# A change to a kernel

A Trainium2 kernel in Tile. Each change is traced through the code before it is run; then its result is given, and at the end why.

## The inputs

From the reference program:

~~~python
D_MODEL = 1024
BATCH = 1
SEQ = 512
DEPTH = 1
HEAD_DIM = 64
N_DIFF_HEADS = (D_MODEL // 2) // (2 * HEAD_DIM)
N_DIL_HEADS = (D_MODEL // 2) // HEAD_DIM
DIFF_WIDTH = N_DIFF_HEADS * 2 * HEAD_DIM
DIL_WIDTH = N_DIL_HEADS * HEAD_DIM
MIX_WIDTH = DIFF_WIDTH + DIL_WIDTH
D_FF = 256 * ((8 * D_MODEL // 3 + 255) // 256)
DILATED_CONFIGS = ((128, 1), (512, 4), (2048, 16))
NUM_BUCKETS = 32
MAX_DISTANCE = 2048
N_BIAS_COLS = 2 * N_DIFF_HEADS + N_DIL_HEADS
Q_BLOCK = 128
EPS = 1e-6
kernel_name = 'hybrid_diffattn_dilated_macaron'
_drawn_inputs = setup_inputs
def setup_inputs(seed: int = 0) -> dict:
    key = jax.random.key(seed)
    ks = jax.random.split(key, 20)
    f32 = jnp.float32
    nrm = lambda k, shape, scale: jax.random.normal(k, shape, f32) * scale
    gain = lambda k, shape: 1.0 + 0.05 * jax.random.normal(k, shape, f32)
    return {
        'x': jax.random.normal(ks[0], (BATCH, SEQ, D_MODEL), f32),
        'ffn1_norm': gain(ks[1], (DEPTH, D_MODEL)),
        'ffn1_w_gate': nrm(ks[2], (DEPTH, D_MODEL, D_FF), D_MODEL ** -0.5),
        'ffn1_w_up': nrm(ks[3], (DEPTH, D_MODEL, D_FF), D_MODEL ** -0.5),
        'ffn1_w_down': nrm(ks[4], (DEPTH, D_FF, D_MODEL), D_FF ** -0.5),
        'mix_norm': gain(ks[5], (DEPTH, D_MODEL)),
        'w_in': nrm(ks[6], (DEPTH, D_MODEL, 3 * MIX_WIDTH), D_MODEL ** -0.5),
        'lambda_q1': nrm(ks[7], (DEPTH, HEAD_DIM), 0.1),
        'lambda_k1': nrm(ks[8], (DEPTH, HEAD_DIM), 0.1),
        'lambda_q2': nrm(ks[9], (DEPTH, HEAD_DIM), 0.1),
        'lambda_k2': nrm(ks[10], (DEPTH, HEAD_DIM), 0.1),
        'subln_gain': gain(ks[11], (DEPTH, 2 * HEAD_DIM)),
        'w_out': nrm(ks[12], (DEPTH, MIX_WIDTH, D_MODEL), MIX_WIDTH ** -0.5),
        'ffn2_norm': gain(ks[13], (DEPTH, D_MODEL)),
        'ffn2_w_gate': nrm(ks[14], (DEPTH, D_MODEL, D_FF), D_MODEL ** -0.5),
        'ffn2_w_up': nrm(ks[15], (DEPTH, D_MODEL, D_FF), D_MODEL ** -0.5),
        'ffn2_w_down': nrm(ks[16], (DEPTH, D_FF, D_MODEL), D_FF ** -0.5),
        'rel_bias': nrm(ks[17], (NUM_BUCKETS, N_BIAS_COLS), 0.3),
        'final_norm': gain(ks[18], (D_MODEL,)),
    }
def setup_inputs(seed=0):
    import zlib
    import numpy as np
    out = dict(_drawn_inputs(seed))
    spreads = {}
    factors = {'lambda_k1': 25.056,
     'lambda_q2': 27.944,
     'lambda_k2': 42.028,
     'ffn2_norm': 3.125,
     'lambda_q1': 8.0,
     'mix_norm': 3.91}
    for name, (base, spread) in spreads.items():
        noise = np.random.default_rng([zlib.crc32(name.encode()), seed]).standard_normal(out[name].shape)
        drawn = base * np.exp(spread * noise) if base else spread * noise
        out[name] = __import__('jax').numpy.asarray(drawn.astype(out[name].dtype))
    for name, factor in factors.items():
        out[name] = (out[name] * factor).astype(out[name].dtype)
    return out
~~~

## The kernel

This version passes the check below. Parts that the changes do not touch are left out, as marked.

~~~python
# ... lines 1 to 3 stand in the diff
import concourse.bacc as _bacc
import concourse.bass as bass
import concourse.tile as _tile
from concourse import mybir
from concourse._compat import with_exitstack
from concourse.bass_utils import run_bass_kernel_spmd as _run
from concourse.masks import make_identity
F32 = mybir.dt.float32
F32R = mybir.dt.float32r
# ... lines 13 to 16 left out
P = 128
S = 512
D = 1024
FF = 2816
KD = D // P
JF = FF // P
HD = 64
NQ = S // P
EPS = 1e-6
LAM0 = 0.8 - 0.6 * math.exp(-0.3 * 0)
NB = 32
MAXD = 2048
RL = 640
BIG = 1.0e30
LAM_MAX = 1.0e30
WARM = 7
# ... lines 33 to 53 stand in the diff
    def slot(i, nm, dt=F32):
        return sl.tile([P, S], dt, tag=f"slot{i}", name=nm)
    def mm_bank(nm):
        return pp.tile([P, S], F32, tag="mm", name=nm, bufs=4)
    cp.tile([P, 96], F32, tag="pad", name="pad")
    xh = [cp.tile([P, S], F32R, tag=f"xh{k}", name=f"xh{k}") for k in range(KD)]
    xl = [cp.tile([P, S], F32R, tag=f"xl{k}", name=f"xl{k}") for k in range(KD)]
    sq = cp.tile([P, S], F32, tag="sq", name="sq")
    ones_m = cp.tile([P, P], F32, tag="ones", name="ones_m")
    ident = cp.tile([P, P], F32, tag="ident", name="ident")
    x = [None] + [cp.tile([P, S], F32, tag=f"x{k}", name=f"x{k}")[:] for k in range(1, KD)]
# ... lines 65 to 81 stand in the diff
        T.matmul(po, wh, mh, start=first, stop=False, skip_group_check=on)
        T.matmul(po, wh, ml, start=False, stop=False, skip_group_check=on)
        T.matmul(po, wl, mh, start=False, stop=last, skip_group_check=on)
    def gain(norm, k):
        return sm[:, norm * KD + k:norm * KD + k + 1]
    def split_x(k, norm, h, l, both=False):
        g = gain(norm, k)
        if both:
            A.activation(h[:, :256], x[k][:, :256], AF.Copy, scale=g)
            V.tensor_scalar_mul(h[:, 256:], x[k][:, 256:], g)
        else:
            A.activation(h[:], x[k], AF.Copy, scale=g)
        V.scalar_tensor_tensor(l[:], x[k], g, h[:].bitcast(F32), op0=ALU.mult, op1=ALU.subtract)
# ... lines 95 to 97 left out
    def square_x(k):
        if k == 0:
            A.activation(sq[:], x[k], AF.Square)
        else:
            t = tp.tile([P, S], F32, tag="ob", name=f"sqt{k}")
            A.activation(t[:], x[k], AF.Square)
            G.tensor_tensor(sq[:], sq[:], t[:], op=ALU.add)
# ... lines 105 to 121 left out
    def rstd(nm, res):
        def means():
            ps = pp.tile([P, S], F32, tag="s", name=f"st_{nm}", bufs=2)
            for i in range(NQ):
                T.matmul(ps[:, i:i + 1], sq[:, i * P:(i + 1) * P], ones_d[:, 0:1],
                         start=True, stop=True)
            v = sp.tile([P, NQ], F32, tag="nv", name=f"nv_{nm}")
            V.tensor_scalar_add(v[:], ps[:, :NQ], EPS)
            y = rsqrt_small(v[:], NQ, nm)
            col = res["col"] = sp.tile([P, NQ], F32, tag="rcol", name=f"rcol_{nm}")
            V.tensor_copy(col[:], y)
            dg = res["dg"] = tp.tile([P, S], F32, tag="ptb", name=f"dg_{nm}")
            for i in range(NQ):
                V.tensor_scalar_mul(dg[:, i * P:(i + 1) * P], ident[:], col[:, i:i + 1])
        def spread():
            pb = pp.tile([P, S], F32, tag="s", name=f"bc_{nm}", bufs=2)
            T.matmul(pb[:], ones_m[:], res["dg"][:], start=True, stop=True)
# ... lines 139 to 145 stand in the diff
        def activated(j, t):
            h = ah[j] = slot(j, f"ah{nm}{j}", F32R)
            l = al[j] = slot(JF + j, f"al{nm}{j}", F32R)
            A.copy(h[:], t[:])
            V.tensor_tensor(l[:], t[:], h[:].bitcast(F32), op=ALU.subtract)
        def gate(j, pg, pu):
            t1 = tp.tile([P, S], F32, tag="ptb", name=f"t1{nm}{j}")
            if j < n0:
                bc = res["bc"]
                V.tensor_tensor(t1[:], pg[:], bc[:], op=ALU.mult)
                A.activation(t1[:], t1[:], AF.Silu)
                t2 = tp.tile([P, S], F32, tag="ob", name=f"t2{nm}{j}")
# ... lines 158 to 163 left out
        def normed_x(p):
            for k in (2 * p, 2 * p + 1):
                n = slot(8 + k, f"nx{nm}{k}")
                nx.append(n)
                V.scalar_tensor_tensor(n[:], x[k], gain(norm, k), res["bc"][:],
                                       op0=ALU.mult, op1=ALU.mult)
# ... lines 170 to 176 stand in the diff
            tl.extend(t[:, :4 * HS] for t in rows)
            th.extend(more[:, 4 * p * HS:4 * (p + 1) * HS] for p in range(3))
            th.append([t[:, 4 * HS:] for t in rows])
        def normed_t(p):
            if p == 0:
# ... lines 182 to 191 stand in the diff
                    A.copy(th[p][:, c], t[:])
                    V.tensor_tensor(tl[p][:, c], t[:], th[p][:, c].bitcast(F32), op=ALU.subtract)
                else:
                    for q, u in enumerate((u0, u1)):
                        h = th[p][2 * i + q]
# ... lines 197 to 283 stand in the diff
            else:
                pg = mm_bank(f"pg{nm}{j}")
                pu = mm_bank(f"pu{nm}{j}")
            for hf in range(2):
                wh, wl = get_w(wgu[j, hf], f"gu{nm}{j}_{hf}")
                for kk in range(4):
                    k = hf * 4 + kk
                    for c, pt in ((0, pg), (1, pu)):
                        o = kk * 256 + c * P
                        mm3(pt[:], wh[:, o:o + P], wl[:, o:o + P], mv[0][k][:], mv[1][k][:],
                            k == 0, k == KD - 1)
                    if (j, k) in hooks:
# ... lines 296 to 326 stand in the diff
    one = sp.tile([P, 1], F32, tag="one", name="one", bufs=1)
    A.copy(one[:], ones_d[:])
    warm = pp.tile([P, S], F32, tag="s", name="warm", bufs=2)
    for i in range(WARM):
# ... lines 331 to 333 left out
    early = early_x("a")
    def add_square(k):
        V.tensor_tensor(sq[:], sq[:], sqts[k][:], op=ALU.add)
# ... lines 337 to 344 stand in the diff
                    nc.sync.dma_start(x0[:], xs)
                else:
                    nc.sync.dma_start(x[k], xT[(k - 1) * P:k * P, :])
# ... lines 348 to 360 left out
                for j in range(2):
                    for c in range(2):
                        o = kk * 512 + (2 * j + c) * P
                        mm3(heads[j][c][:], h[:, o:o + P], l[:, o:o + P],
                            early[0][k][:], early[1][k][:], k == 0, k == KD - 1)
        add_square(KD - 1)
# ... lines 367 to 379 stand in the diff
            T.matmul(pb[:16, :320], rb[:], oh[:, c0:c0 + 320], start=True, stop=True)
            V.tensor_tensor(bv[:, c0:c0 + 320], ac[:, c0:c0 + 320], pb[:16, :320],
                            op=ALU.subtract)
        nc.gpsimd.dma_start(dt_[:], bv)
# ... lines 384 to 386 left out
        nc.sync.dma_start(b[:], bass.AP(tensor=ap.tensor, offset=ap.offset,
                                        ap=[[1, P], [1, S]]))
        return b
# ... lines 390 to 399 stand in the diff
    V.tensor_tensor(lp, lt[:, 0:2, :], lt[:, 2:4, :], op=ALU.mult)
    ls = sp.tile([P, 2], F32, tag="lme", name="ls", bufs=1)
    V.reduce_sum(ls[:], lp, axis=AX.X)
# ... lines 403 to 423 left out
    at = {}
    def put(t, rank, f, *a):
        at.setdefault(t, []).append((rank, f, a))
    units, chunks = [], []
    held = {}
# ... lines 429 to 432 left out
    def load(n):
        if n < len(units) and n not in loaded:
            loaded[n] = load_w(*units[n])
            ready[n] = loaded[n][1:]
    def high(n, c):
        raw, h, l = loaded[n]
        A.copy(h[:, c:c + 512], raw[:, c:c + 512])
    def low(n, c):
        raw, h, l = loaded[n]
        V.tensor_tensor(l[:, c:c + 512], raw[:, c:c + 512], h[:, c:c + 512].bitcast(F32),
                        op=ALU.subtract)
    def prep(n, now=False):
# ... lines 445 to 460 left out
        st = {}
# ... lines 462 to 487 left out
        st = {}
# ... lines 489 to 548 left out
        st = {}
# ... lines 550 to 587 left out
            ptb = tp.tile([P, S], F32, tag="ptb", name=f"ptb{u}{m}{i}", bufs=2)
# ... lines 589 to 600 left out
            ob_ = tp.tile([P, S], F32, tag="ob", name=f"ob{u}")
# ... lines 602 to 614 left out
        def scale(a=0, b=NQ):
# ... lines 616 to 680 left out
        wh, wl = ready[wo_units[m]]
# ... lines 682 to 694 left out
    means, spread = rstd("n2", held)
# ... lines 696 to 702 left out
    with tc.manual_schedule(engines={mybir.EngineType.PE, mybir.EngineType.DVE,
                                     mybir.EngineType.Activation}):
# ... lines 705 to 728 left out
    early = early_x("b")
# ... lines 730 to 734 left out
    for m in range(WO, KD):
        if m > WO:
            prep(wo_units[m], True)
# ... lines 738 to 815 stand in the diff
    n = np.maximum(n, 0)
    ex = NB // 2
    nf = np.maximum(n, 1).astype(np.float32)
# ... lines 819 to 822 left out
def _shape_constants():
# ... lines 824 to 826 left out
    onehot = ((np.arange(NB)[:, None] == b[None, :]) & ok[None, :]).astype(np.float32)
    mult = ((d <= 128) * 1 + (d % 4 == 0) * 1 + (d % 16 == 0) * 1) * ok
    addc = np.zeros((16, RL), np.float32)
# ... lines 830 to 832 left out
def kernel(x, ffn1_norm, ffn1_w_gate, ffn1_w_up, ffn1_w_down, mix_norm, w_in,
# ... lines 834 to 836 left out
    def pair_tiles(l, r):
        n = l.shape[1] // P
        t = np.stack([a(l).reshape(2, 4, P, n, P), a(r).reshape(2, 4, P, n, P)], axis=0)
        return np.ascontiguousarray(t.transpose(4, 1, 3, 2, 0, 5)).reshape(n, 2, P, 1024)
    def col_tiles(w):
        k = w.shape[0] // P
# ... lines 843 to 852 stand in the diff
                              .transpose(0, 4, 1, 3, 2, 5)).reshape(4, 2, P, 1024)
    gcol = lambda g: a(g).reshape(KD, P).T
    smalls = np.concatenate([gcol(ffn1_norm), gcol(mix_norm), gcol(ffn2_norm), gcol(final_norm),
                             a(subln_gain).reshape(P, 1)], axis=1)
    lams = np.concatenate([a(lambda_q1), a(lambda_q2), a(lambda_k1), a(lambda_k2)], axis=1)
    xT = a(x[0]).T
    onehot, addc = _shape_constants()
    wgu1 = pair_tiles(a(ffn1_w_gate[0]), a(ffn1_w_up[0]))
    wf = wgu1[:2].reshape(2, 2, P, 2, 2, 256).transpose(1, 3, 2, 4, 0, 5).reshape(4, P, 1024)
    arrays = {
        "xs": np.ascontiguousarray(np.concatenate([xT[:P], smalls], axis=1)),
        "xT": np.ascontiguousarray(xT[P:]),
# ... lines 865 to 877 stand in the diff
        "addc": addc,
    }
    nc = _bacc.Bacc("TRN2", target_bir_lowering=False, num_devices=1,
                    dynamic_dma_scratch_size=4096)
    args = [nc.dram_tensor(n + "_dram", arrays[n].shape, mybir.dt.from_np(arrays[n].dtype),
                           kind="ExternalInput").ap() for n in _INS]
    args.append(nc.dram_tensor("out_0_dram", _OUT_SHAPE, F32, kind="ExternalOutput").ap())
# ... lines 885 to 888 left out
~~~

## The check

Each version is built for the chip and then run in the instruction-level simulator with its race detector on. The run must end, and the outputs must be finite and agree with the reference within bounds. A version can fail by a data race, a semaphore race, a deadlock, NaN or inf, wrong values, a read of memory that it has not written, or a refusal by the build. The simulator fills memory that was never written with NaN and refuses most reads of bytes that still belong to an earlier tile. Tile gives a tile its slot at its first write; tiles of one tag take their slots in the order in which the code first writes them, while other ready work may be reordered; a deadlock over slots is found when the kernel is built. The race detector takes semaphore waits and drains, with what follows from them, as order. Queue order serves between TensorE's matmuls and transposes, except in the row-tile case below; on another engine it does not order a compute instruction's write after an earlier compute instruction's read, whatever the distance. It also counts as data races, when nothing orders them, two engines on one PSUM bank and 32-partition quadrant, reads included; two matmuls from different row tiles of one tiling mode into one bank and quadrant; and two Pool instructions in which different Q7 cores both read or both write the same 16 partitions, the cores being counted from each operand's start partition. A wait on an engine's compute instruction covers its earlier compute instructions. Most reads of SBUF or PSUM bytes last written under another tensor's name are refused, padding included.

## Change 1, to the kernel above

~~~diff
--- before.py
+++ after.py
@@ -1,3 +1,4 @@
+import heapq
 import math
 from contextlib import ExitStack
 import numpy as np
@@ -33,21 +34,30 @@
 DIRECT = (0, 7)
 EARLY = (5, 3)
 PAIRED = (6, 4)
+PLAIN = 6
+SEVEN = (("a11", "w", "b11"), ("s3", "z", "t3"), ("s2", "x", "t2"), ("a12", "w", "b21"),
+         ("s1", "y", "t1"), ("a22", "x", "t4"), ("s4", "y", "b22"))
+LAST_SEVEN = SEVEN[:4] + (SEVEN[5], SEVEN[4], SEVEN[6])
+PAIR_SLOTS = ((6, 7, 16, 17, 18, 19, 20), (28, 29, 30, 31, 32, 33, 21),
+              (34, 35, 36, 37, 38, 39, 40), (41, 42, 12, 13, 43, 14, 15))
+GROUP_SUMS = (((8, 9), (10, 11), (8, 9), (10, 11)), ((8, 9), (10, 11), (0, 1), (2, 3)))
+STEP, PLAIN_STEP = 1410, 4080
 HS = S // 2
+ODD = 8
 F32_MAX = 3.4028234e38
 PSUM = bass.MemoryType.PSUM
 DRAM = bass.MemoryType.DRAM
 OFF = [0, 128, 384, 768]
 @with_exitstack
-def tile_macaron(ctx: ExitStack, tc, xs, xT, wf, wgu1, wst1, wd1, wqk, wv, wo, wgu2, wst2, wd2,
-                 lams, relb, onehot, addc, out):
+def tile_macaron(ctx: ExitStack, tc, xs, xT, wf, wgu1, wst1, wd1, wdg1, wqk, wv, wo, wgu2, wst2, wd2,
+                 wdg2, lams, relb, onehot, addc, out):
     nc = tc.nc
     V, A, G, T = nc.vector, nc.scalar, nc.gpsimd, nc.tensor
     ctx.enter_context(tc.manual_schedule(engines={mybir.EngineType.PE}))
     cp = ctx.enter_context(tc.tile_pool(name="cp", bufs=1))
     sl = ctx.enter_context(tc.tile_pool(name="sl", bufs=1))
+    tp = ctx.enter_context(tc.tile_pool(name="tp", bufs=2))
     wp = ctx.enter_context(tc.tile_pool(name="wp", bufs=3))
-    tp = ctx.enter_context(tc.tile_pool(name="tp", bufs=2))
     sp = ctx.enter_context(tc.tile_pool(name="sp", bufs=4))
     pp = ctx.enter_context(tc.tile_pool(name="pp", bufs=4, space=PSUM))
     dp = ctx.enter_context(tc.tile_pool(name="dp", bufs=1, space=DRAM))
@@ -65,17 +75,21 @@
     x0 = sp.tile([P, S + 4 * KD + 1], F32, tag="x0", name="x0", bufs=1)
     sm = x0[:, S:]
     x[0] = x0[:, :S]
-    def load_w(src, nm, n=1024):
+    w_all = wp.tile([P, 6 * 1024 + ODD], F32R, tag="w", name="w", bufs=1)
+    w_used = [0]
+    def w_place(shift=0):
+        o = w_used[0] % 3 * 1024 + shift
+        w_used[0] += 1
+        return w_all[:, o:o + 1024], w_all[:, 3072 + o:4096 + o]
+    def load_w(src, nm, n=1024, shift=0):
         raw = wp.tile([P, 1024], F32, tag="raw", name=f"raw_{nm}")
         nc.sync.dma_start(raw[:, :n], src)
-        h = wp.tile([P, 1024], F32R, tag="wh", name=f"wh_{nm}")
-        l = wp.tile([P, 1024], F32R, tag="wl", name=f"wl_{nm}")
-        return raw, h, l
+        return (raw, *w_place(shift))
     def split_w(raw, h, l, a, b):
         A.copy(h[:, a:b], raw[:, a:b])
         V.tensor_tensor(l[:, a:b], raw[:, a:b], h[:, a:b].bitcast(F32), op=ALU.subtract)
-    def get_w(src, nm, n=1024):
-        raw, h, l = load_w(src, nm, n)
+    def get_w(src, nm, n=1024, shift=0):
+        raw, h, l = load_w(src, nm, n, shift)
         split_w(raw, h, l, 0, n)
         return h, l
     def mm3(po, wh, wl, mh, ml, first, last, on=False):
@@ -139,7 +153,8 @@
             bc = res["bc"] = cp.tile([P, S], F32, tag="rbc", name=f"rbc_{nm}")
             V.tensor_copy(bc[:], pb[:])
         return means, spread
-    def ffn(wgu, wst, wd, n0, n1, norm, early, res, nm, hooks, first=None, last_halves=None):
+    def ffn(wgu, wst, wd, wdg, n0, n1, norm, early, res, nm, hooks, ended, first=None,
+            bias=None, last=None):
         eh, el = early
         ah, al, due = [None] * JF, [None] * JF, []
         nx, th, tl = [], [], []
@@ -170,7 +185,6 @@
                 A.copy(xh[k][:], n[:])
                 V.tensor_tensor(xl[k][:], n[:], xh[k][:].bitcast(F32), op=ALU.subtract)
         def t_places():
-            tp.tile([P, 8], F32, tag="odd", name=f"odd{nm}", bufs=1)
             rows = [tp.tile([P, 5 * HS], F32R, tag=f"pr{p % 2}", name=f"tt{nm}{p}")
                     for p in range(4)]
             more = tp.tile([P, 12 * HS], F32R, tag="tx", name=f"tx{nm}", bufs=1)
@@ -182,10 +196,12 @@
                 t_places()
             t0, t1 = nx[2 * p], nx[2 * p + 1]
             u0, u1 = slice(0, HS), slice(HS, S)
-            V.tensor_tensor(t0[:, u0], t0[:, u1], t0[:, u0], op=ALU.subtract)
+            V.tensor_tensor(t0[:, u0], t0[:, u0], t0[:, u1], op=ALU.subtract)
             V.tensor_tensor(t0[:, u1], t1[:, u1], t0[:, u1], op=ALU.subtract)
-            V.tensor_tensor(t1[:, u1], t1[:, u1], t0[:, u0], op=ALU.subtract)
-            V.tensor_tensor(t1[:, u0], t1[:, u0], t1[:, u1], op=ALU.subtract)
+            V.scalar_tensor_tensor(t1[:, u1], t1[:, u1], -1.0, t0[:, u0],
+                                   op0=ALU.mult, op1=ALU.subtract)
+            V.scalar_tensor_tensor(t1[:, u0], t1[:, u1], -1.0, t1[:, u0],
+                                   op0=ALU.mult, op1=ALU.subtract)
             for i, t in enumerate((t0, t1)):
                 c = slice(i * S, (i + 1) * S)
                 if p < 3:
@@ -197,87 +213,320 @@
                         A.copy(h, t[:, u])
                         V.tensor_tensor(tl[p][:, i * S + q * HS:i * S + (q + 1) * HS], t[:, u],
                                         h.bitcast(F32), op=ALU.subtract)
-        def block(k, half):
-            c = slice(half * HS, (half + 1) * HS)
-            return xh[k][:, c], xl[k][:, c]
-        def pair(j):
-            src = [wst[j + i - n1] for i in range(2)]
-            ups = [up(j + i, src[i][1]) for i in range(2)] if j == n1 else []
-            (r0, h0, l0), (r1, h1, l1) = [load_w(src[i][0], f"sg{nm}{j + i}") for i in range(2)]
-            u0, u1 = slice(0, 512), slice(512, 1024)
-            h2, l2, h3, l3 = [wp.tile([P, 1024], F32R, tag=t, name=f"{t}_{i}{nm}{j}")
-                              for i in (2, 3) for t in ("wh", "wl")]
-            s1 = tp.tile([P, S], F32, tag="ob", name=f"s1{nm}{j}")
-            s2 = tp.tile([P, S], F32, tag="ob", name=f"s2{nm}{j}")
-            def split(t, h, l):
-                A.copy(h, t)
-                V.tensor_tensor(l, t, h.bitcast(F32), op=ALU.subtract)
-                return h, l
-            a11 = split(r0[:, u0], h0[:, u0], l0[:, u0])
-            V.tensor_tensor(s1[:], r1[:, u0], r1[:, u1], op=ALU.add)
-            V.tensor_tensor(s2[:], s1[:], r0[:, u0], op=ALU.subtract)
-            w2 = split(s2[:], h0[:, u1], l0[:, u1])
-            w1 = split(s1[:], h1[:, u0], l1[:, u0])
-            V.tensor_tensor(r1[:, u0], r0[:, u0], r1[:, u0], op=ALU.subtract)
-            w3 = split(r1[:, u0], h1[:, u1], l1[:, u1])
-            a12 = split(r0[:, u1], h2[:, u0], l2[:, u0])
-            V.tensor_tensor(s2[:], r0[:, u1], s2[:], op=ALU.subtract)
-            a22 = split(r1[:, u1], h2[:, u1], l2[:, u1])
-            w4 = split(s2[:], h3[:, u0], l3[:, u0])
-            pa, pb, pc, pd = [mm_bank(f"p{c}{nm}{j}")[:, :HS] for c in "wxyz"]
-            def product(po, w, mv, first, last):
-                for p in range(4):
-                    o = slice(p * P, (p + 1) * P)
-                    mm3(po, w[0][:, o], w[1][:, o], *mv(p), first and p == 0, last and p == 3, not first)
-            def b(i, half):
-                return lambda p: block(2 * p + i, half)
-            def t(i):
-                c = slice(i * HS, (i + 1) * HS)
-                return lambda p: (th[p][i] if p == 3 else th[p][:, c], tl[p][:, c])
-            g0 = tp.tile([P, S], F32, tag="ptb", name=f"g0{nm}{j}")
-            g1 = tp.tile([P, S], F32, tag="ptb", name=f"g1{nm}{j}")
-            w = sq[:, :HS] if (j // 2) % 2 else sq[:, HS:]
-            left, right = slice(0, HS), slice(HS, S)
-            product(pa, a11, b(0, 0), True, True)
-            A.copy(w, pa)
-            product(pb, w2, t(3), True, True)
-            V.tensor_tensor(w, pb, w, op=ALU.add)
-            product(pc, w1, t(0), True, True)
-            product(pd, w3, t(1), True, True)
-            V.tensor_tensor(g1[:, right], pd, w, op=ALU.add)
-            V.tensor_tensor(g1[:, right], pc, g1[:, right], op=ALU.add)
-            product(pa, a12, b(1, 0), False, True)
-            A.activation(g0[:, left], pa, AF.Silu)
-            product(pd, a22, t(2), False, True)
-            V.tensor_tensor(g1[:, left], pd, w, op=ALU.add)
-            A.activation(g1[:], g1[:], AF.Silu)
-            product(pc, w4, b(1, 1), False, True)
-            V.tensor_tensor(g0[:, right], pc, w, op=ALU.add)
-            A.activation(g0[:, right], g0[:, right], AF.Silu)
-            for i, g in enumerate((g0, g1)):
-                pu = ups[i] if ups else up(j + i, src[i][1])
-                V.tensor_tensor(g[:], pu[:], g[:], op=ALU.mult)
-                activated(j + i, g)
-        def up(j, src):
-            wh, wl = get_w(src, f"su{nm}{j}")
-            pu = pp.tile([P, S], F32, tag="t", name=f"pu{nm}{j}", bufs=2)
+        def up(j):
+            wh, wl = up_w[j]
+            pu = ups[j] = pp.tile([P, S], F32, tag="t", name=f"pu{nm}{j}", bufs=2)
             for k in range(KD):
-                o = slice(k * P, (k + 1) * P)
+                o = k // 2 * P + k % 2 * 4 * P
+                o = slice(o, o + P)
                 mm3(pu[:], wh[:, o], wl[:, o], xh[k][:], xl[k][:], k == 0, k == KD - 1)
-                prepared(j, k)
-            return pu
+                yield k
+        def up_weights(j):
+            up_w[j] = get_w(wst[j - n1][1], f"su{nm}{j}")
+        ups, up_w = {}, {}
+        left, right = slice(0, HS), slice(HS, S)
+        units = [("g", n1)]
+        for j in range(n1 + 2, PLAIN + 8, 2):
+            units += [("g", j), ("u", j)]
+        units += [("p", m) for m in range(5)] + [("d", 0, m) for m in range(0, KD, 2)]
+        for j in range(PLAIN + 8, JF, 2):
+            units += [("g", j), ("u", j)]
+        units += [("p", m) for m in range(5, KD)] + [("d", 1, m) for m in range(0, KD, 2)]
+        ops, begin, starts, now = [], {}, [], 0
+        for u in units:
+            begin[u] = len(ops)
+            seven = LAST_SEVEN if last is not None and u == units[-1] else SEVEN
+            for o in (("p",),) if u[0] == "p" else seven:
+                ops.append((u, o))
+                starts.append(now)
+                now += PLAIN_STEP if u[0] == "p" else STEP
+        starts.append(now)
+        def rows(u):
+            if u[0] == "d":
+                return wdg[u[1], u[2]], wdg[u[1], u[2] + 1]
+            return [wst[u[1] + i - n1][int(u[0] == "u")] for i in range(2)]
+        def sum_slots(u):
+            if u[0] == "d":
+                return GROUP_SUMS[u[1]][u[2] // 2]
+            if u == units[0]:
+                return PAIR_SLOTS[0][:2]
+            if u[1] == PLAIN + 8:
+                return GROUP_SUMS[0][u[0] == "u"]
+            o = 2 if u[0] == "g" else 4
+            return PAIR_SLOTS[(u[1] - PLAIN) // 2 % 4][o:o + 2]
+        sums, raws, second, made, half, g, hs = {}, {}, {}, {}, [], {}, {}
+        def weight_sums(u):
+            r0, r1 = rows(u)
+            a11, a21, a22 = r0[:, :512], r1[:, :512], r1[:, 512:]
+            sums[u] = []
+            for i, (a, b) in enumerate(((a21, a22), (a11, a21))):
+                t = slot(sum_slots(u)[i], f"s{2 * i + 1}{nm}{'_'.join(map(str, u))}")
+                nc.sync.dma_start(t[:], a)
+                nc.gpsimd.dma_start(t[:], b, accum_op=ALU.add)
+                sums[u].append(t)
+        def load(u):
+            raws[u] = []
+            whole = [wd[u[1]]] if u[0] == "p" else [rows(u)[0], rows(u)[1][:, 512:]]
+            for a in whole:
+                t = wp.tile([P, 1024], F32, tag="raw", name=f"raw{len(raws[u])}{nm}{u[0]}")
+                nc.sync.dma_start(t[:, :a.shape[-1]], a)
+                raws[u].append(t)
+        def source(t):
+            u, o = ops[t]
+            r0 = raws[u][0]
+            if o[0] == "p":
+                return r0[:, :PLAIN * P]
+            return {"a11": r0[:, :512], "a12": r0[:, 512:], "a22": raws[u][-1][:, :512],
+                    "s1": sums[u][0][:], "s3": sums[u][1][:], "s2": second.get(u),
+                    "s4": second.get(u)}[o[0]]
+        def total(t):
+            u, o = ops[t]
+            r0 = raws[u][0]
+            if o[0] == "s2":
+                s2 = second[u] = tp.tile([P, S], F32, tag="ob", name=f"s2{nm}{t}")[:]
+                V.tensor_tensor(s2, sums[u][0][:], r0[:, :512], op=ALU.add)
+            else:
+                V.tensor_tensor(second[u], r0[:, 512:], second[u], op=ALU.add)
+        def high(t):
+            u, o = ops[t]
+            if o[0] == "p":
+                half.clear()
+                h, l = w_place()
+                made[t] = h[:, :PLAIN * P], l[:, :PLAIN * P]
+            else:
+                if not half:
+                    h, l = w_place(ODD)
+                    half.extend([(h[:, :512], l[:, :512]), (h[:, 512:], l[:, 512:])])
+                    if t and ops[t - 1][1][0] == "p":
+                        half.pop(0)
+                made[t] = half.pop(0)
+            A.copy(made[t][0], source(t))
+        def low(t):
+            h, l = made[t]
+            V.tensor_tensor(l, source(t), h.bitcast(F32), op=ALU.subtract)
+        def moving(u, block):
+            if u[0] == "d":
+                return [hs[PLAIN + 8 * u[1] + 2 * p][block] for p in range(4)]
+            if block[0] == "b":
+                k, c = int(block[1]) - 1, (left, right)[int(block[2]) - 1]
+                return [(xh[2 * p + k][:, c], xl[2 * p + k][:, c]) for p in range(4)]
+            i = ("t1", "t3", "t4", "t2").index(block)
+            c = slice(i * HS, (i + 1) * HS)
+            return [(th[p][i] if p == 3 else th[p][:, c], tl[p][:, c]) for p in range(4)]
+        events, count = [], [0]
+        def at(time, rank, f, *a):
+            count[0] += 1
+            heapq.heappush(events, (time, rank, count[0], f, a))
+        def put(time, f, *a):
+            at(time, 0, f, *a)
+        def run(until):
+            while events and events[0][0] <= until:
+                _, _, _, f, a = heapq.heappop(events)
+                f(*a)
+        def add(o, a, b):
+            V.tensor_tensor(o, a, b, op=ALU.add)
+        def mul(o, a, b):
+            V.tensor_tensor(o, a, b, op=ALU.mult)
+        def less(o, a, b):
+            V.tensor_tensor(o, a, b, op=ALU.subtract)
+        def stt(o, a, f, b, op1):
+            V.scalar_tensor_tensor(o, a, f, b, op0=ALU.mult, op1=op1)
+        def product(t):
+            u, o = ops[t]
+            h, l = made.pop(t)
+            if o[0] == "p":
+                m = u[1]
+                po = mm_bank(f"pd{nm}{m}")
+                for k in range(PLAIN):
+                    c = slice(k * P, (k + 1) * P)
+                    mm3(po[:], h[:, c], l[:, c], ah[k][:], al[k][:], k == 0, k == PLAIN - 1)
+                put(starts[t + 1], stt, x[m], po[:], 0.5, x[m], ALU.add)
+                return
+            if t == begin[u]:
+                made[u] = {}
+                for b, tag in zip("wxyz", bank_tags(u)):
+                    made[u][b] = pp.tile([P, S], F32, tag=tag, name=f"p{b}{u[0]}{nm}{t}",
+                                         bufs=4 if tag == "mm" else 2)[:, :HS]
+            banks = made[u]
+            seeded = o[0] not in ("a11", "s3")
+            for p, mv in enumerate(moving(u, o[2])):
+                c = slice(p * P, (p + 1) * P)
+                mm3(banks[o[1]], h[:, c], l[:, c], *mv, not seeded and p == 0, p == 3, seeded)
+            if o[0] == "a11":
+                put(starts[t + 1], A.copy, banks["x"], banks["w"])
+            elif o[0] == "s2":
+                put(starts[t + 1], A.copy, banks["y"], banks["x"])
+            elif u[0] == "d":
+                down_step(starts[t + 1], u, o[0], banks)
+            else:
+                pair_step(starts[t + 1], u, o[0], banks)
+        def bank_tags(u):
+            seq = [v for v in units if v[0] != "p"]
+            n = seq.index(u)
+            return ("mm",) * 4 if n == 0 or n % 2 else ("s", "t", "t", "s")
+        def pair_step(t, u, o, banks):
+            j = u[1]
+            pw, px, py, pz = (banks[b] for b in "wxyz")
+            p7 = (sq if u[0] == "u" else res["bc"])[:, left]
+            if o == "s3":
+                put(t, A.copy, p7, pz)
+            elif u[0] == "g":
+                if o == "a12":
+                    def first_block():
+                        g[j] = [tp.tile([P, S], F32, tag="ptb", name=f"g{r}{nm}{j}")
+                                for r in range(2)]
+                        A.activation(g[j][0][:, left], pw, AF.Silu)
+                    put(t, first_block)
+                    return
+                if o == "s2":
+                    return
+                g0, g1 = g[j]
+                if o == "s1":
+                    put(t, add, g1[:, right], py, p7)
+                elif o == "a22":
+                    put(t, add, g1[:, left], px, p7)
+                    put(t + STEP, lambda: A.activation(g1[:], g1[:], AF.Silu, scale=-1.0))
+                elif o == "s4":
+                    put(t, A.activation, g0[:, right], py, AF.Silu)
+                    if j == n1:
+                        for r in (1, 0):
+                            put(t + (2 - r) * STEP, mul, g[j][r][:], ups[j + r][:], g[j][r][:])
+                        kept(j, t + STEP, t + 2 * STEP, t + 2 * STEP)
+            else:
+                g0, g1 = g[j]
+                if o == "a12":
+                    put(t, mul, g0[:, left], pw, g0[:, left])
+                elif o == "s1":
+                    put(t, add, sq[:, right], py, p7)
+                elif o == "a22":
+                    put(t, add, sq[:, left], px, p7)
+                    put(t, stt, g1[:], sq[:], -1.0, g1[:], ALU.mult)
+                elif o == "s4":
+                    put(t, mul, g0[:, right], py, g0[:, right])
+                    kept(j, t - STEP, t - 3 * STEP, t)
+        def kept(j, t1, t0, t2):
+            g0, g1 = g[j]
+            def cast(o, a):
+                A.copy(o, a)
+            def rest(o, a, h):
+                V.tensor_tensor(o, a, h.bitcast(F32), op=ALU.subtract)
+            def parts(t, h, l, a):
+                put(t, cast, h, a)
+                put(t + STEP, rest, l, a, h)
+            if j < PLAIN:
+                for r, t in ((1, t1), (0, t2)):
+                    h = ah[j + r] = slot(j + r, f"ah{nm}{j + r}", F32R)
+                    l = al[j + r] = slot(JF + j + r, f"al{nm}{j + r}", F32R)
+                    parts(t + STEP, h[:], l[:], g[j][r][:])
+                return
+            places = [lambda n=n, i=i: slot(i, f"h{n}{nm}{j}", F32R)
+                      for n, i in enumerate(PAIR_SLOTS[(j - PLAIN) // 2 % 4])]
+            t = {}
+            def b11():
+                t["b"] = places[0]()
+                A.copy(t["b"][:, left], g0[:, left])
+            def b2():
+                t["h2"] = places[1]()
+                A.copy(t["h2"][:], g1[:])
+            def b2_rest():
+                t["l2"] = places[2]()
+                rest(t["l2"][:], g1[:], t["h2"][:])
+            def t0_parts():
+                t["h0"] = places[3]()
+                A.copy(t["h0"][:], g0[:])
+            def t0_rest():
+                t["l0"] = places[4]()
+                rest(t["l0"][:], g0[:], t["h0"][:])
+            def t1_parts():
+                t["h1"] = places[5]()
+                A.copy(t["h1"][:], g1[:])
+            def t1_rest():
+                t["l1"] = places[6]()
+                rest(t["l1"][:], g1[:], t["h1"][:])
+                b = hs[j] = {"b11": (t["b"][:, left], t["b"][:, right])}
+                for n, i, c in (("b21", 2, left), ("b22", 2, right), ("t1", 0, left),
+                                ("t3", 0, right), ("t4", 1, left), ("t2", 1, right)):
+                    b[n] = t[f"h{i}"][:, c], t[f"l{i}"][:, c]
+            put(t0 + STEP, b11)
+            put(t0 + 2 * STEP, lambda: rest(t["b"][:, right], g0[:, left], t["b"][:, left]))
+            put(t1 + STEP, b2)
+            n = max(t1, t2) + STEP
+            put(n, b2_rest)
+            put(n, less, g0[:, left], g0[:, left], g0[:, right])
+            put(n, less, g0[:, right], g1[:, right], g0[:, right])
+            put(n + STEP, t0_parts)
+            put(n + STEP, stt, g1[:, right], g1[:, right], -1.0, g0[:, left], ALU.subtract)
+            put(n + STEP, stt, g1[:, left], g1[:, right], -1.0, g1[:, left], ALU.subtract)
+            put(n + 2 * STEP, t0_rest)
+            put(n + 2 * STEP, t1_parts)
+            put(n + 3 * STEP, t1_rest)
+        def down_step(t, u, o, banks):
+            _, group, m = u
+            pw, px, py, pz = (banks[b] for b in "wxyz")
+            p7 = res["bc"][:, left]
+            x0_, x1_ = x[m], x[m + 1]
+            if o == "s3":
+                put(t, A.copy, p7, pz)
+                for c in (left, right):
+                    put(t + STEP, stt, x1_[:, c], p7, -0.5, x1_[:, c], ALU.add)
+            elif o == "a12":
+                put(t, stt, x0_[:, left], pw, 0.5, x0_[:, left], ALU.add)
+            elif o == "s1":
+                put(t, stt, x1_[:, right], py, -0.5, x1_[:, right], ALU.add)
+            elif o == "a22":
+                put(t, stt, x1_[:, left], px, -0.5, x1_[:, left], ALU.add)
+            else:
+                put(t, stt, x0_[:, right], py, 0.5, x0_[:, right], ALU.add)
+            if last is not None and u == units[-1]:
+                last(t, o, put)
+            elif group == 1 and o in ("a22", "s4"):
+                ended(m + (o == "a22"), t, put)
+        def pipeline():
+            seen = {}
+            for t, (u, o) in enumerate(ops):
+                if o[0] == "p":
+                    at(starts[t] - 2 * PLAIN_STEP, 1, load, u)
+                    at(starts[t] - 2 * STEP, 3, high, t)
+                    at(starts[t] - STEP, 2.5, low, t)
+                else:
+                    if t == begin[u]:
+                        if u != units[0]:
+                            time, s0 = starts[t] - 14 * STEP, sum_slots(u)
+                            if s0 in seen:
+                                time = max(time, starts[begin[seen[s0]] + 2])
+                            seen[s0] = u
+                            at(time, 1, weight_sums, u)
+                        at(starts[t] - 7 * STEP, 1.5, load, u)
+                    if o[0] in ("s2", "s4"):
+                        at(starts[t] - 5 * STEP, 2, total, t)
+                    at(starts[t] - 4 * STEP, 3, high, t)
+                    at(starts[t] - 3 * STEP, 2.5, low, t)
+                at(starts[t], 4, product, t)
+            if bias is not None:
+                at(starts[begin["p", 5]], 5, bias[0])
+                at(starts[begin["d", 1, 0] + 2], 5, bias[1])
+            up_weights(n1 + 1)
+            for i in range(2):
+                for k in up(n1 + i):
+                    prepared(n1 + i, k)
+                    run((8 * i + k - 15) * 680)
+            run(1 << 40)
         j0 = 0
         if first is not None:
             j0 = 2
             due += first
         prepare = {(n0 - 2 + p // 2, 1 + p % 2 * 4): (normed_x, p) for p in range(4)}
         prepare.update({(n0, 3): (normed_t, 0), (n0, 7): (normed_t, 1),
-                        (n0 + 1, 3): (normed_t, 2), (n0 + 2, 3): (normed_t, 3)})
+                        (n0 + 1, 3): (normed_t, 2), (n0 + 2, 0): (normed_t, 3)})
         def prepared(j, k):
             if (j, k) in prepare:
                 f, p = prepare[j, k]
                 f(p)
+        order = ExitStack()
         for j in range(j0, n1):
+            if j == n0:
+                order.enter_context(tc.manual_schedule(engines={mybir.EngineType.SP,
+                                                                mybir.EngineType.Pool}))
             mv = (eh, el) if j < n0 else (xh, xl)
             if j == 2 and first is not None:
                 pg, pu = [pp.tile([P, S], F32, tag="t", name=f"p{c}{nm}2", bufs=2) for c in "gu"]
@@ -296,31 +545,16 @@
                         hooks[j, k]()
                         while due and "bc" in res:
                             gate(*due.pop(0))
+                    if (j, k) == (n1 - 1, 5):
+                        up_weights(n1)
                     prepared(j, k)
+                    if (j, k) == (n0, 0):
+                        weight_sums(units[0])
             due.append((j, pg, pu))
             while due and "bc" in res:
                 gate(*due.pop(0))
-        for j in range(n1, JF, 2):
-            pair(j)
-        for m in range(KD):
-            if m == 1 and "down" in hooks:
-                hooks["down"]()
-            if m == KD - 1 and last_halves is not None:
-                parts = [get_w(wd[m, :, c0 * P:min(JF, c0 + 8) * P], f"d{nm}{m}_{c0}",
-                               min(8, JF - c0) * P) for c0 in range(0, JF, 8)]
-                last_halves(parts, ah, al)
-                break
-            po = mm_bank(f"pd{nm}{m}")
-            for c0 in range(0, JF, 8):
-                n = min(8, JF - c0)
-                wh, wl = get_w(wd[m, :, c0 * P:(c0 + n) * P], f"d{nm}{m}_{c0}", n * P)
-                for kk in range(n):
-                    k = c0 + kk
-                    o = kk * P
-                    mm3(po[:], wh[:, o:o + P], wl[:, o:o + P], ah[k][:], al[k][:],
-                        k == 0, k == JF - 1)
-            V.scalar_tensor_tensor(x[m], po[:], 0.5, x[m], op0=ALU.mult, op1=ALU.add)
-            yield m
+        with order, tc.manual_schedule(engines={mybir.EngineType.DVE, mybir.EngineType.Activation}):
+            pipeline()
     G.memset(ones_m[:], 1.0)
     ones_d = sp.tile([P, 1], F32, tag="onesd", name="ones_d", bufs=1)
     G.memset(ones_d[:], 1.0 / D)
@@ -337,8 +571,7 @@
     with tc.manual_schedule(engines={mybir.EngineType.DVE, mybir.EngineType.Activation}):
         for t in range(4):
             raw = wp.tile([P, 1024], F32, tag="raw", name=f"raw_f{t}")
-            h = wp.tile([P, 1024], F32R, tag="wh", name=f"wh_f{t}")
-            l = wp.tile([P, 1024], F32R, tag="wl", name=f"wl_f{t}")
+            h, l = w_place()
             for kk in range(2):
                 k = 2 * t + kk
                 if k == 0:
@@ -367,13 +600,17 @@
     firsts = [(j, *heads[j]) for j in range(2)]
     make_identity(nc, ident)
     dt_ = dp.tile([16, RL], F32, name="bias_rows")
-    def bias_rows():
+    bias_in = []
+    def bias_load():
         oh = tp.tile([P, 1280], F32, tag="pr0", name="oh")[:NB, :RL]
         nc.gpsimd.dma_start(oh, onehot)
         rb = sp.tile([NB, 16], F32, tag="rb", name="rb", bufs=1)
         nc.gpsimd.dma_start(rb[:], relb)
         ac = tp.tile([P, 1280], F32, tag="pr1", name="ac")[:16, :RL]
         nc.gpsimd.dma_start(ac, addc)
+        bias_in.extend([oh, rb, ac])
+    def bias_rows():
+        oh, rb, ac = bias_in
         bv = tp.tile([P, 1280], F32, tag="pr0", name="bv")[:16, :RL]
         for c0 in (0, 320):
             pb = pp.tile([P, S], F32, tag="s", name=f"pbias{c0}", bufs=2)
@@ -390,10 +627,24 @@
     n1 = {}
     means, spread = rstd("n1", n1)
     means()
-    for m in ffn(wgu1, wst1, wd1, EARLY[0], PAIRED[0], 0, early, n1, "a",
-                 {(2, 2): spread, "down": bias_rows}, firsts):
-        split_x(m, 1, xh[m], xl[m])
-        square_x(m)
+    def squared(m, t, put):
+        if m == 0:
+            put(t + STEP, A.activation, sq[:], x[m], AF.Square)
+            return
+        sqt = {}
+        def square():
+            sqt[0] = tp.tile([P, S], F32, tag="ptb", name=f"sqd{m}")
+            A.activation(sqt[0][:], x[m], AF.Square)
+        put(t + STEP, square)
+        put(t + 2 * STEP, lambda: V.tensor_tensor(sq[:], sq[:], sqt[0][:], op=ALU.add))
+    def to_mixer(m, t, put):
+        g = gain(1, m)
+        put(t + STEP, lambda: A.activation(xh[m][:], x[m], AF.Copy, scale=g))
+        squared(m, t, put)
+        put(t + 2 * STEP, lambda: V.scalar_tensor_tensor(xl[m][:], x[m], g, xh[m][:].bitcast(F32),
+                                                  op0=ALU.mult, op1=ALU.subtract))
+    ffn(wgu1, wst1, wd1, wdg1, EARLY[0], PAIRED[0], 0, early, n1, "a", {(2, 2): spread}, to_mixer,
+        firsts, (bias_load, bias_rows))
     lt = tp.tile([P, S], F32, tag="ob", name="lt")[:, :4 * HD].rearrange("p (a d) -> p a d", a=4)
     nc.gpsimd.dma_start(lt.rearrange("p a d -> p (a d)"), lams.to_broadcast([P, 4 * HD]))
     lp = tp.tile([P, S], F32, tag="ob", name="lp")[:, :2 * HD].rearrange("p (a d) -> p a d", a=2)
@@ -738,78 +989,72 @@
         wo_ps[m] = mm_bank(f"pwo{m}")
         wo_mm(m, range(KD))
         wo_end(m)
-    m7 = KD - 1
     eps = sp.tile([P, 1], F32, tag="eps", name="eps", bufs=1)
     G.memset(eps[:], EPS)
-    def last_halves(parts, ah, al):
-        st = {}
-        def products(hh, ks):
-            if ks[0] == 0:
-                st["po", hh] = mm_bank(f"pdl{hh}")
-            c = slice(hh * HS, (hh + 1) * HS)
-            for k in ks:
-                wh, wl = parts[k // 8]
-                o = (k % 8) * P
-                mm3(st["po", hh][:, :HS], wh[:, o:o + P], wl[:, o:o + P], ah[k][:, c], al[k][:, c],
-                    k == 0, k == JF - 1)
-        def update(hh):
-            c = slice(hh * HS, (hh + 1) * HS)
-            V.scalar_tensor_tensor(x[m7][:, c], st["po", hh][:, :HS], 0.5, x[m7][:, c],
-                                   op0=ALU.mult, op1=ALU.add)
-            t = st["sq", hh] = tp.tile([P, S], F32, tag="ob", name=f"sql{hh}")
-            A.activation(t[:, :HS], x[m7][:, c], AF.Square)
-        def means(hh):
-            ps = pp.tile([P, S], F32, tag="s", name=f"st_n4{hh}", bufs=2)
-            n = NQ // 2
-            for i in range(n):
-                c = slice((hh * n + i) * P, (hh * n + i + 1) * P)
-                T.matmul(ps[:, i:i + 1], sq[:, c], ones_d[:, 0:1], start=True, stop=False)
-                T.matmul(ps[:, i:i + 1], st["sq", hh][:, i * P:(i + 1) * P], ones_d[:, 0:1],
-                         start=False, stop=True)
-            y = sp.tile([P, n], F32, tag="ly", name=f"ly{hh}")
-            t = sp.tile([P, n], F32, tag="lt", name=f"lt{hh}")
-            A.activation(y[:], ps[:, :n], AF.Sqrt, bias=eps[:])
-            V.reciprocal(y[:], y[:])
-            V.scalar_tensor_tensor(t[:], y[:], -0.5, y[:], op0=ALU.mult, op1=ALU.mult)
-            V.scalar_tensor_tensor(t[:], ps[:, :n], EPS, t[:], op0=ALU.add, op1=ALU.mult)
-            V.scalar_tensor_tensor(y[:], t[:], 1.5, y[:], op0=ALU.add, op1=ALU.mult)
-            dg = st["dg", hh] = tp.tile([P, S], F32, tag="ptb", name=f"dgl{hh}")
-            for i in range(n):
-                V.tensor_scalar_mul(dg[:, i * P:(i + 1) * P], ident[:], y[:, i:i + 1])
-        def spread(hh):
-            pb = pp.tile([P, S], F32, tag="t", name=f"bcl{hh}", bufs=2)
-            T.matmul(pb[:, :HS], ones_m[:], st["dg", hh][:, :HS], start=True, stop=True)
-            c = slice(hh * HS, (hh + 1) * HS)
-            for g2 in range(KD // 2):
-                y = cp.tile([P, S], F32, tag=f"xh{hh * 4 + g2}", name=f"y{hh}{g2}")
-                y2 = y[:].rearrange("p (m q) -> p m q", m=2)
-                for j in range(2):
-                    m = 2 * g2 + j
-                    V.scalar_tensor_tensor(y2[:, j, :], x[m][:, c], sm[:, 3 * KD + m:3 * KD + m + 1],
-                                           pb[:, :HS], op0=ALU.mult, op1=ALU.mult)
-                    if hh == 1 and g2 == KD // 2 - 1:
-                        nc.sync.dma_start(out[m * P:(m + 1) * P, c], y2[:, j, :])
-                if hh == 0 or g2 < KD // 2 - 1:
-                    nc.sync.dma_start(
-                        out[2 * g2 * P:(2 * g2 + 2) * P, c].rearrange("(m p) q -> p m q", p=P), y2)
-        root = sp.tile([P, 1], F32, tag="root", name="root", bufs=1)
-        A.activation(root[:], sq[:, :1], AF.Sqrt)
-        products(0, range(JF))
-        update(0)
-        products(1, range(0, 5))
-        means(0)
-        products(1, range(5, 11))
-        spread(0)
-        products(1, range(11, JF))
-        update(1)
-        means(1)
-        spread(1)
+    root = sp.tile([P, 1], F32, tag="root", name="root", bufs=1)
+    fin = {}
+    def last(t, o, put):
+        left, right = slice(0, HS), slice(HS, S)
+        if o == "s3":
+            fin["sq"] = [slot(4 + i, f"sql{i}") for i in range(2)]
+        q6, q7 = fin["sq"]
+        for name, n, q, c in (("a12", KD - 2, q6, left), ("a22", KD - 1, q7, left),
+                              ("s1", KD - 1, q7, right), ("s4", KD - 2, q6, right)):
+            if o == name:
+                put(t, A.activation, q[:, c], x[n][:, c], AF.Square)
+        if o == "s3":
+            put(t, A.activation, root[:], eps[:], AF.Sqrt)
+        elif o == "s1":
+            put(t, final_means, 0)
+        elif o == "s4":
+            put(t, final_end)
+    def final_means(hh):
+        ps = pp.tile([P, S], F32, tag="mm", name=f"st_n4{hh}", bufs=4)
+        n = NQ // 2
+        for i in range(n):
+            c = slice((hh * n + i) * P, (hh * n + i + 1) * P)
+            for q, src in enumerate((sq, *fin["sq"])):
+                T.matmul(ps[:, i:i + 1], src[:, c], ones_d[:, 0:1], start=q == 0, stop=q == 2)
+        y = sp.tile([P, n], F32, tag="ly", name=f"ly{hh}")
+        t = sp.tile([P, n], F32, tag="lt", name=f"lt{hh}")
+        A.activation(y[:], ps[:, :n], AF.Sqrt, bias=eps[:])
+        V.reciprocal(y[:], y[:])
+        V.scalar_tensor_tensor(t[:], y[:], -0.5, y[:], op0=ALU.mult, op1=ALU.mult)
+        V.scalar_tensor_tensor(t[:], ps[:, :n], EPS, t[:], op0=ALU.add, op1=ALU.mult)
+        V.scalar_tensor_tensor(y[:], t[:], 1.5, y[:], op0=ALU.add, op1=ALU.mult)
+        dg = fin["dg", hh] = tp.tile([P, S], F32, tag="ptb", name=f"dgl{hh}")
+        for i in range(n):
+            V.tensor_scalar_mul(dg[:, i * P:(i + 1) * P], ident[:], y[:, i:i + 1])
+    def final_spread(hh):
+        pb = fin["pb", hh] = pp.tile([P, S], F32, tag="mm", name=f"bcl{hh}", bufs=4)
+        T.matmul(pb[:, :HS], ones_m[:], fin["dg", hh][:, :HS], start=True, stop=True)
+    def final_out(hh, pairs):
+        c = slice(hh * HS, (hh + 1) * HS)
+        pb = fin["pb", hh]
+        for g2 in pairs:
+            y = cp.tile([P, S], F32, tag=f"xh{hh * 4 + g2}", name=f"y{hh}{g2}")
+            y2 = y[:].rearrange("p (m q) -> p m q", m=2)
+            for j in range(2):
+                m = 2 * g2 + j
+                V.scalar_tensor_tensor(y2[:, j, :], x[m][:, c], sm[:, 3 * KD + m:3 * KD + m + 1],
+                                       pb[:, :HS], op0=ALU.mult, op1=ALU.mult)
+                if hh == 1 and g2 == KD // 2 - 1:
+                    nc.sync.dma_start(out[m * P:(m + 1) * P, c], y2[:, j, :])
+            if hh == 0 or g2 < KD // 2 - 1:
+                nc.sync.dma_start(
+                    out[2 * g2 * P:(2 * g2 + 2) * P, c].rearrange("(m p) q -> p m q", p=P), y2)
+    def final_end():
+        final_spread(0)
+        final_out(0, range(1))
+        final_means(1)
+        final_out(0, range(1, 4))
+        final_spread(1)
+        final_out(1, range(4))
     n3 = {}
     means, spread = rstd("n3", n3)
-    for m in ffn(wgu2, wst2, wd2, EARLY[1], PAIRED[1], 2, early, n3, "b",
-                 {(0, 4): means, (0, 7): spread}, last_halves=last_halves):
-        square_x(m)
-_INS = ["xs", "xT", "wf", "wgu1", "wst1", "wd1", "wqk", "wv", "wo", "wgu2", "wst2", "wd2",
+    ffn(wgu2, wst2, wd2, wdg2, EARLY[1], PAIRED[1], 2, early, n3, "b",
+        {(0, 4): means, (0, 7): spread}, squared, last=last)
+_INS = ["xs", "xT", "wf", "wgu1", "wst1", "wd1", "wdg1", "wqk", "wv", "wo", "wgu2", "wst2", "wd2", "wdg2",
         "lams", "relb", "onehot", "addc"]
 _OUT_SHAPE = [D, S]
 def _bucket(n):
@@ -843,10 +1088,14 @@
         n = w.shape[1] // P
         return np.ascontiguousarray(a(w).reshape(k, P, n, P).transpose(2, 1, 0, 3)).reshape(n, P, k * P)
     def block_tiles(g, u, n):
-        g, u = [col_tiles(t)[n:].reshape(JF - n, P, KD, P) for t in (g, u)]
-        g = np.concatenate([g[:, :, 0::2], g[:, :, 1::2]], axis=2)
-        return np.ascontiguousarray(np.stack([g, u], axis=1)).reshape(JF - n, 2, P, KD * P)
+        t = np.stack([col_tiles(w)[n:].reshape(JF - n, P, KD, P) for w in (g, u)], axis=1)
+        t = np.concatenate([t[:, :, :, 0::2], t[:, :, :, 1::2]], axis=3)
+        return np.ascontiguousarray(t).reshape(JF - n, 2, P, KD * P)
+    def group_tiles(w):
+        t = w[:, :, PLAIN * P:].reshape(KD, P, 2, 4, 2, P)
+        return np.ascontiguousarray(t.transpose(2, 0, 1, 4, 3, 5)).reshape(2, KD, P, 8 * P)
     wi = a(w_in[0])
+    wd1, wd2 = col_tiles(a(ffn1_w_down[0])), col_tiles(a(ffn2_w_down[0]))
     qa, ka, va, qb, kb, vb = [wi[:, i * 512:(i + 1) * 512] for i in range(6)]
     wqk = pair_tiles(np.concatenate([qa, qb], 1), np.concatenate([ka, kb], 1))
     wv = np.ascontiguousarray(np.stack([va, vb]).reshape(2, 2, 4, P, 2, 256)
@@ -865,13 +1114,15 @@
         "wf": np.ascontiguousarray(wf),
         "wgu1": np.ascontiguousarray(wgu1[:PAIRED[0]]),
         "wst1": block_tiles(ffn1_w_gate[0], ffn1_w_up[0], PAIRED[0]),
-        "wd1": col_tiles(a(ffn1_w_down[0])),
+        "wd1": np.ascontiguousarray(wd1[:, :, :PLAIN * P]),
+        "wdg1": group_tiles(wd1),
         "wqk": wqk,
         "wv": wv,
         "wo": col_tiles(a(w_out[0])),
         "wgu2": np.ascontiguousarray(pair_tiles(a(ffn2_w_gate[0]), a(ffn2_w_up[0]))[:PAIRED[1]]),
         "wst2": block_tiles(ffn2_w_gate[0], ffn2_w_up[0], PAIRED[1]),
-        "wd2": col_tiles(a(ffn2_w_down[0])),
+        "wd2": np.ascontiguousarray(wd2[:, :, :PLAIN * P]),
+        "wdg2": group_tiles(wd2),
         "lams": np.ascontiguousarray(lams),
         "relb": a(rel_bias),
         "onehot": onehot,
~~~

### Trace

Step 1, inventory by hunk.
- - Imports and constants: `heapq`, `PLAIN`, `SEVEN`, `LAST_SEVEN`, `PAIR_SLOTS`, `GROUP_SUMS`, `STEP`, `PLAIN_STEP`, `ODD`.
- Signature and pools: `wdg1`, `wdg2` added; `tp` moved before `wp`.
- Weights: tags `wh`/`wl` become one tile `w_all` [128, 6152], handed out by `w_place`.
- `t_places`/`normed_t`: pad tile removed, signs of the T blocks changed.
- `pair` and the down loop are replaced by an event heap. It touches tags `mm`, `s`, `t`, `slotN`, `raw`, `ob`, `ptb`, plus `sq` and `res["bc"]`.
- Plain loop: SP/Pool manual order from `n0`, `up_weights(n1)`, first `weight_sums`.
- Bias: load and compute split.
- `squared`, `to_mixer`: new callbacks that sum the squares into `sq`.
- Tail: `last`, `final_means`, `final_spread`, `final_out`, `final_end`.
- Host: `block_tiles`, `group_tiles`, sliced `wd`.

Step 2, algebra. The DMAs give s1 = a21+a22 and s3 = a11+a21; `total` gives s2 = s1+a11 and s4 = a12+s2. That is Winograd's form with the second row negated. `normed_t` gives t1 = b11-b12, t3 = b22-b12, t2 = -b22-t1, t4 = -t2-b21. Banks: w = P1, x = P1+P6, y = x+P5+P3, z = P7. The second output row is then x+a22*t4+P7 and the intermediate y+P7, both negated. `scale=-1.0`, `-1.0` and `-0.5` undo that. In `kept` the same four combinations are formed from g0 and g1. The signs agree.

Step 3, host layout. Gate and up tiles put even k first, and `up` reads `k // 2 * P + k % 2 * 4 * P`: k=0 gives 0, k=1 gives 512, k=7 gives 896. `group_tiles` gives (group, m, partition, parity, pair, column), matching `moving` with `hs[PLAIN + 8 * u[1] + 2 * p]`. Layouts agree.

Step 4, seeded PSUM. Does the matmul after `A.copy, banks["x"], banks["w"]` add or overwrite? The PSUM page of the Trainium skill says ScalarE writes leave the bits alone, and a matmul without first_mm adds only where they are set. Banks x and y are in `mm` or `t`. Both `t` slots were last filled by the two `pu` products, 512 columns wide; `mm` banks were filled by plain gate and up products, also 512 wide. Later starts set columns 0:256, the same range that is seeded. The one-column starts of `rstd` and the 320-column starts of the bias are in tag `s`, which serves only w and z, and those begin with `start`; the one-column starts of `final_means` are in `mm`, after the last seed there. The bits are set wherever a seed is used.

Step 5, last unit's banks. For n1=6 there are 7+4+8+4 = 23 seven-step units, for n1=4 there are 25. Last index 22 or 24 is even, so it uses s,t,t,s and the `mm` tiles of `final_means` do not wait on it. In `LAST_SEVEN` y is copied from x at the step after s2, before a22 adds to x.

Step 6, overlap inside `w_all`. A shifted high part in place 2 covers 2056:3080, and an unshifted low part in place 0 begins at 3072. Can `low` of a plain op damage the second half of a shifted place before its product is emitted? Before p0 there are 49 ops (FFN a) or 63 (FFN b), odd, so the last place uses only its first half, ending at 2568. Before p5 there are 84 ops, the first taking only a second half, leaving 83: again odd. After a plain op, op 2 is the first that could write 3072:3080. Its `high` is at start-2820, after p4's product at start-4080. No overlap occurs in use.

Step 7, timing of `kept` for an up unit. At s4 with end time t, g1 was finished at t-STEP and is copied at t. b11 is taken from g0 left, multiplied after a12. The differences wait until t+STEP, after g0 right is multiplied at t; `b2_rest` is queued ahead of the g1 rewrites. Reads precede the in-place rewrites.

Step 8, the sum of squares. Which callback runs first for m=0 and m=1 of group 1? The line is `ended(m + (o == "a22"), t, put)`: a22 is step 5 and ends x[1]; s4 is step 6 and ends x[0]. Call the unit start 0, in STEPs.
- product(a22) runs at 5, with t=6: `squared(1)` puts the square at 7 and `V.tensor_tensor(sq[:], sq[:], sqt[0][:], op=ALU.add)` at 8.
- product(s4) runs at 6, with t=7: `squared(0)` puts `A.activation, sq[:], x[m], AF.Square` at t+STEP = 8.
Both are at time 8 with rank 0. The heap's third key is `count`, and the add was counted earlier. So the add is popped first, putting x[1]² onto old `sq` contents. Then the activation overwrites all of `sq` with x[0]².

Step 9, does anything restore it? `starts` are integers with equal spacing, so the tie is exact. `u == units[-1]` is m=6, so this unit is ordinary. Tile keeps write after write in written order, so the x[0]² write wins. For m=2, a22 callbacks of the next unit come 7 steps later and add normally. `sq` ends as the sum over m = 0,2,3,...,7; x[1]² is absent.

Step 10, effect. In FFN a, `sq` feeds `rstd("n2", held)`, so mix_norm divides by a mean lacking one eighth of the channels. In FFN b, `final_means` sums `(sq, *fin["sq"])`: chunks 0,2,3,4,5 plus 6 and 7. The mean is about 7/8, and the final scale is about sqrt(8/7) = 1.069 too large. All outputs move by some 7 percent, finite.

Step 11, remaining places. Old `sq` at the early add was written by the last up unit, so there is no unwritten read. The accumulating DMA follows the plain one on the same tile, and its issue from Pool is the queue the DMA page requires. The VectorE ops take at most one PSUM tensor input: `add(..., py, p7)` has p7 in SBUF. `fin["sq"]` halves are all written before `final_means` reads them: a12 and a22 give the left halves, and s1 and s4 the right. Slot deadlock over `ptb`, `ob` and `raw` cannot be wholly settled, since some surrounding lines are left out; nothing printed shows a cycle.

Step 12, weighing. The lost x[1]² follows from a fixed heap order and holds on every schedule. The open risk is a slot cycle found at build, for which no printed line speaks. The forecast is finite outputs with wrong scale.

Verdict before the run: it gives wrong values (chance of passing: 6 in 100).

### Result

The version deadlocked.

~~~text
DeadlockException: Deadlock detected!
Tile raw1ag_1080 (needed by I-1081, InstDMACopy from kernel.py::272) is waiting for a slot of tag 'raw' of pool 'wp' (bufs=3); all of that tag's slots are held by raw0ag_1078, raw0au_932, raw1au_934.
Tile g1a8_1016 (needed by I-1038, InstTensorTensor from kernel.py::327) is waiting for a slot of tag 'ptb' of pool 'tp' (bufs=2); all of that tag's slots are held by g0a8_1015, g1a6_876.
If the tiles on a line above must be live at the same time, raise bufs= for their tag or give some of them another tag.
  line 1136, in kernel: with _tile.TileContext(nc) as tc:
~~~

## Trying a fix

`g1a8_1016` waits for `g0a8_1015` or `g1a6_876`. Count STEPs from the start of `("g", 6)`. Its s4 branch multiplies g1 at 8 and g0 at 9, so `kept` has n = 10 and `t1_rest`, the last reader of `g1a6`, at 13. Unit `("g", 8)` puts `add, g1[:, right]` at 12, earlier on the same ordered VectorE queue: a cycle. `raw1ag_1080` waits behind it, since the uses of `raw0au_932` and `raw1au_934` are queued there too. The changed times also overwrite g0 left at 10, before the b11 remainder reads it at 11. The repair must end by 12 and read first; multiplying g0 at 7 and g1 at 8 supplies both, without a buffer. Step 8's heap tie in `squared` is mended too: m=1 arrives first and must initialise `sq`.

~~~diff
--- before.py
+++ after.py
@@ -390,7 +390,7 @@
                     put(t, A.activation, g0[:, right], py, AF.Silu)
                     if j == n1:
-                        for r in (1, 0):
-                            put(t + (2 - r) * STEP, mul, g[j][r][:], ups[j + r][:], g[j][r][:])
-                        kept(j, t + STEP, t + 2 * STEP, t + 2 * STEP)
+                        for r in (0, 1):
+                            put(t + r * STEP, mul, g[j][r][:], ups[j + r][:], g[j][r][:])
+                        kept(j, t + STEP, t, t)
             else:
                 g0, g1 = g[j]
@@ -629,5 +629,5 @@
     means()
     def squared(m, t, put):
-        if m == 0:
+        if m == 1:
             put(t + STEP, A.activation, sq[:], x[m], AF.Square)
             return
~~~

Now n = 9: the b11 remainder precedes the subtraction by count, `t0_rest` falls at 11 before `first_block`, and `t1_rest` at 12 before the add, both ties won by earlier counts. `sq` is initialised at 7 and x[0]² added at 9. FFN b's first pair finishes by 10. No space is added. The remaining risk is another slot cycle or a wrong value that the build error hid; a pass is more likely than not. Chance of passing: 72 in 100.

The patched version passed the check.

The run confirms that the patched version builds and gives values within bounds; it was not run on a chip. The patch cures the fault: the last read of the old tile now precedes the write that waits for its slot, in the same queue. It adds no buffer and gives up no part of the change. The margin is thin, since `t1_rest` and the add share time 12 and only `count` separates them. No run tested the reordered multiplications and the `squared` hunk alone.

## Why change 1 failed

The stated check says that a tile takes its slot at its first write; an engine in manual order cannot pass that write to reach the read that frees the slot. Before the change only the PE was ordered by hand here, and `pair` wrote all uses of its `ptb` tiles before the next pair began. For the other two faults, the heap pops by time and settles ties at one rank by `count`, and Tile keeps conflicting accesses in the order written: the g0 rewrite came a STEP before the read, and the `sq` add won a tie.

On a chip. The build stops while the instructions are being ordered, so no program exists and nothing reaches a chip.

The trace in hindsight. Step 11 failed: "nothing printed shows a cycle", with omitted lines as the ground. Every deciding line is printed: `first_block`, `pair_step`, `kept`, and `bufs=2` on `tp`.

Step 7 timed `kept` only for an up unit. There `t1_rest` comes 4 STEPs into the next unit and the next first write of a `g1` tile at 5, safe by one step. The branch `if j == n1` was never timed. It passes later arguments, and another gate unit follows at once. The same omission hid the late read of g0 left for the b11 remainder. In the second FFN n1 = 4 takes the `j < PLAIN` branch, whose `g1` rest stands 3 STEPs into the next unit, so both slips arise only in the first FFN.

The fault of steps 8 to 10 is real by the printed heap order. The build stopped before any value existed, so no run showed its effect, and the patched version removes it. Step 12 ranked it first, though a build-time deadlock comes before any value. Its words on the slot cycle, "for which no printed line speaks", are false for the same reason as step 11.

Step 6 is wrong that after a plain op "op 2 is the first that could write 3072:3080". Op 0 takes the second half of its place, which in place 2 is 2568:3080, and its `high` comes at start-5640, before the last plain product at start-4080. It does no harm because place 0 then belongs to the plain op before the last, whose product is at start-8160.

To carry over. When a hand-written schedule fixes an engine's order, compare, for each tag and also for the first unit's special branch, the last read of the old tile with the first write of the tile that takes its slot. Check in the same branch that each read comes before the in-place rewrite.
